# A change to a kernel

A Trainium2 kernel in Tile for eight cores. Each change is traced through the code before it is run; then its result is given, and at the end why.

## The inputs

From the reference program:

~~~python
D_MODEL = 1024
BATCH = 1
SEQ = 128
DEPTH = 1
DEC_BATCH = 1
DEC_SEQ = 256
PAST_LEN = 128
GRID_W = 64
NA_HEADS = 8
NA_HEAD_DIM = 64
NA_WIDTH = NA_HEADS * NA_HEAD_DIM
WIN_H_MAX = 8
WIN_W = 16
COL_BLOCK = 16
COL_SPAN = COL_BLOCK + WIN_W
CTX_Q_BLOCK = 128
FNET_GROUPS = 4
FNET_GROUP_DIM = 64
FNET_WIDTH = FNET_GROUPS * FNET_GROUP_DIM
CONV_WIDTH = 256
CONV_KERNEL = 31
N_BRANCH = 3
IN_COLS = 3 * NA_WIDTH + FNET_WIDTH + 2 * CONV_WIDTH + N_BRANCH * D_MODEL
N_MOD = 6
MOE_GROUPS = 4
EXPERTS_PER_GROUP = 8
N_EXPERTS = MOE_GROUPS * EXPERTS_PER_GROUP
EXPERT_TOPK = 2
EXPERT_HIDDEN = 256
EPS = 1e-6
NEG_INF = -1e30
kernel_name = 'hybrid_na_fnet_conv_hmoe_diffusion_step'
_drawn_inputs = setup_float32
def setup_float32(seed: int = 0) -> dict:
    key = jax.random.key(0)
    ks = iter(jax.random.split(key, 40))
    def nrm(shape, scale):
        return jax.random.normal(next(ks), shape, jnp.float32) * scale
    d = D_MODEL
    return {
        'x_prompt': nrm((BATCH, SEQ, d), 1.0),
        'x_sample': nrm((DEC_BATCH, DEC_SEQ, d), 1.0),
        'cache_k': nrm((DEC_BATCH, DEPTH, NA_HEADS, PAST_LEN, NA_HEAD_DIM), 1.0),
        'cache_v': nrm((DEC_BATCH, DEPTH, NA_HEADS, PAST_LEN, NA_HEAD_DIM), 1.0),
        'c': nrm((DEC_BATCH, d), 1.0),
        'c_ctx': nrm((d,), 1.0),
        'w_mod': nrm((DEPTH, d, N_MOD * d), 0.5 * d ** -0.5),
        'b_mod': nrm((DEPTH, N_MOD * d), 0.02),
        'norm1_g': 1.0 + nrm((DEPTH, d), 0.05),
        'w_in': nrm((DEPTH, d, IN_COLS), d ** -0.5),
        'rpb': nrm((DEPTH, NA_HEADS, 2 * WIN_H_MAX - 1, 2 * WIN_W - 1), 0.1),
        'w_attn_o': nrm((DEPTH, NA_WIDTH, d), NA_WIDTH ** -0.5),
        'w_fnet': nrm((DEPTH, FNET_WIDTH, d), FNET_WIDTH ** -0.5),
        'conv_dw': nrm((DEPTH, CONV_KERNEL, CONV_WIDTH), CONV_KERNEL ** -0.5),
        'conv_b': nrm((DEPTH, CONV_WIDTH), 0.02),
        'conv_ln_g': 1.0 + nrm((DEPTH, CONV_WIDTH), 0.05),
        'conv_ln_b': nrm((DEPTH, CONV_WIDTH), 0.02),
        'w_conv_o': nrm((DEPTH, CONV_WIDTH, d), CONV_WIDTH ** -0.5),
        'w_out': nrm((DEPTH, d, d), d ** -0.5),
        'norm2_g': 1.0 + nrm((DEPTH, d), 0.05),
        'w_group': nrm((DEPTH, d, MOE_GROUPS), d ** -0.5),
        'b_group': nrm((DEPTH, MOE_GROUPS), 0.01),
        'w_router': nrm((DEPTH, d, N_EXPERTS), d ** -0.5),
        'b_router': nrm((DEPTH, N_EXPERTS), 0.01),
        'w1': nrm((DEPTH, N_EXPERTS, d, EXPERT_HIDDEN), d ** -0.5),
        'w3': nrm((DEPTH, N_EXPERTS, d, EXPERT_HIDDEN), d ** -0.5),
        'w2': nrm((DEPTH, N_EXPERTS, EXPERT_HIDDEN, d), EXPERT_HIDDEN ** -0.5),
        'final_g': 1.0 + nrm((d,), 0.05),
    }
def setup_float32(seed=0):
    import zlib
    import numpy as np
    out = dict(_drawn_inputs(seed))
    spreads = {}
    factors = {'cache_k': 3.934,
     'cache_v': 3.151,
     'rpb': 64.0,
     'conv_b': 8.0,
     'conv_ln_g': 6.199,
     'conv_ln_b': 8.0,
     'norm2_g': 2.68,
     'b_group': 8.0,
     'b_router': 8.0}
    for name, (base, spread) in spreads.items():
        noise = np.random.default_rng([zlib.crc32(name.encode()), seed]).standard_normal(out[name].shape)
        drawn = base * np.exp(spread * noise) if base else spread * noise
        out[name] = __import__('jax').numpy.asarray(drawn.astype(out[name].dtype))
    for name, factor in factors.items():
        out[name] = (out[name] * factor).astype(out[name].dtype)
    return out
def setup_inputs():
    return {k: jnp.asarray(v).astype(jnp.bfloat16) for k, v in setup_float32(0).items()}
~~~

## The kernel

This version passes the check below. Parts that the changes do not touch are left out, as marked.

~~~python
import numpy as np
import ml_dtypes
from concourse import mybir
import concourse.bass as bass
BF = mybir.dt.bfloat16
F32 = mybir.dt.float32
HF = mybir.dt.float16
ALU = mybir.AluOpType
ACTF = mybir.ActivationFunctionType
AX = mybir.AxisListType
G8 = [list(range(8))]
ALL = ("core_a", "core_b", "hbm")
EPS = 1e-6
C = 64
def input_shard_spec():
    return {
        "cache_k": (None, None, ALL, None, None),
        "cache_v": (None, None, ALL, None, None),
        "c": (None, ALL),
        "c_ctx": (ALL,),
        "w_mod": (None, ALL, None),
        "rpb": (None, ALL, None, None),
# ... lines 23 to 28 left out
def _constants():
    p = np.arange(128)
    ident = np.eye(128)
# ... lines 32 to 35 left out
    small = np.concatenate([ident, upper, upper + ident, stack, iota1, flip], axis=1)
# ... lines 37 to 52 left out
    return f(small), h(dft), h(d64), f(neg)
def bc(ap, n):
    return bass.AP(ap.tensor, ap.offset, [*[list(d) for d in ap.ap], [0, n]])
def kernel(tc, ins, outs):
    nc = tc.nc
    V, S, P, T, SP = nc.vector, nc.scalar, nc.gpsimd, nc.tensor, nc.sync
# ... lines 59 to 63 left out
    pid = nc.partition_id()
    with tc.tile_pool(name="sb", bufs=1) as sb, tc.tile_pool(name="ps", bufs=8, space=bass.MemoryType.PSUM) as psp:
        share = {
            "hall": "xt", "ry0": "hT", "ht": "junk", "yt0": "junk2", "w2_3": "wmod", "w2_2": "win",
        }
        def st(name, shape, dt=BF):
            return sb.tile(shape, dt, name=name, tag=share.get(name, name))
        def ps():
            return psp.tile([128, 512], F32, name="bank", tag="bank")
        def psh():
            return psp.tile([128, 1024], HF, name="bank", tag="bank")
        def psb():
            return psp.tile([128, 1024], BF, name="bank", tag="bank")
        queue = []
        hold = []
        AFTER = mybir.DependencyInfo(mybir.DependencyClass.Sync, mybir.DependencyReason.DATA)
        def ld(out, in_, depth=4, small=False):
            i = SP.dma_start(out=out, in_=in_)
            if small:
                return
            if hold:
                tc.add_manual_dep(i.ins, hold.pop().ins.name, AFTER)
            if len(queue) >= depth:
                tc.add_manual_dep(i.ins, queue[-depth].ins.name, AFTER)
            queue.append(i)
# ... lines 89 to 91 left out
        S.dma_start(out=cc_raw[:, 0:1], in_=ins["c_ctx"][:].rearrange("(p o) -> p o", o=1))
        S.dma_start(out=cc_raw[:, 1:2], in_=ins["c"][0].rearrange("(p o) -> p o", o=1))
# ... lines 94 to 97 left out
        ones1k = st("ones1k", [128, 1])
# ... lines 99 to 101 left out
        wmod = st("wmod", [128, 6144])
        for h in range(2):
            SP.dma_start(out=wmod[:, 1024 * h:1024 * h + 1024], in_=ins["w_mod"][0][:, 1024 * h:1024 * h + 1024])
        xt = st("xt", [128, 3, 1024])
        xs_v = ins["x_sample"][0].rearrange("(j p) d -> j p d", p=128)
        SP.dma_start(out=xt[:, 0, :], in_=ins["x_prompt"][0])
        SP.dma_start(out=xt[:, 1, :], in_=xs_v[0])
        SP.dma_start(out=xt[:, 2, :], in_=xs_v[1])
        small = st("small", [128, 608])
        S.dma_start(out=small[:], in_=small_d[:, :])
        ident, upper, upperi, stack, iota1, flip = (small[:, 0:128], small[:, 128:256], small[:, 256:384], small[:, 384:416], small[:, 416:480], small[:, 480:608])
        vecs = st("vecs", [56, 128])
        S.dma_start(out=vecs[0:48, :], in_=ins["b_mod"][0].rearrange("(b p) -> b p", p=128))
        S.dma_start(out=vecs[48:56, :], in_=ins["norm1_g"][0].rearrange("(b p) -> b p", p=128))
        win = st("win", [128, 8, 256])
        w_in = ins["w_in"][0]
        def load_win(lo, n, off):
            SP.dma_start(out=win[:, :, lo:lo + n], in_=w_in[:, bass.ds(off, n)].rearrange("(k p) n -> p k n", p=128))
        wac = st("wac", [128, 8, 64])
        SP.dma_start(out=wac[:, :, 0:32], in_=w_in[:, bass.ds(pid * 32 + 1792, 32)].rearrange("(k p) n -> p k n", p=128))
        SP.dma_start(out=wac[:, :, 32:64], in_=w_in[:, bass.ds(pid * 32 + 2048, 32)].rearrange("(k p) n -> p k n", p=128))
# ... lines 123 to 126 left out
        SP.dma_start(out=cdw[0:31, :], in_=ins["conv_dw"][0])
        ck = st("ck", [128, 64])
        SP.dma_start(out=ck[:], in_=ins["cache_k"][0, 0, 0])
        braw = st("braw", [64, 7, 64])
        rp = ins["rpb"][:, :, :, :]
        SP.dma_start(out=braw[:], in_=bass.AP(rp.tensor, rp.offset + 4 * 31 - 48, [[1, 64], [31, 7], [1, 64]]))
        neg = st("neg", [64, 64])
        SP.dma_start(out=neg[:], in_=neg_d[:, :])
# ... lines 135 to 137 left out
        SP.dma_start(out=vctx[:], in_=ins["cache_v"][0, 0, 0])
# ... lines 139 to 143 left out
        d64 = st("d64", [64, 64], HF)
        ld(d64[:], d64_d[bass.ds(pid % 2, 1), :, :].rearrange("o a b -> (o a) b"), small=True)
        lnv = st("lnv", [20, 128])
        lnl = ((0, 8, ins["norm2_g"][0]), (8, 16, ins["final_g"][:]), (16, 18, ins["conv_ln_g"][0]), (18, 20, ins["conv_ln_b"][0]))
        for h in range(2, 6):
            lo, hi, v = lnl[h - 2]
            ld(lnv[lo:hi, :], v.rearrange("(b p) -> b p", p=128), small=True)
            ld(wmod[:, 1024 * h:1024 * h + 1024], ins["w_mod"][0][:, 1024 * h:1024 * h + 1024])
        wgt = st("wgt", [128, 8, 384])
        for m in range(3):
            for h in range(2):
                ld(wgt[:, 4 * h:4 * h + 4, 128 * m:128 * m + 128], w_in[512 * h:512 * h + 512, bass.ds(pid * 128 + 2304 + 1024 * m, 128)].rearrange("(k p) n -> p k n", p=128))
        xo = st("xo", [48, 1024])
        wfc = st("wfc", [128, 4, 128])
        wo = st("wo", [128, 4, 128])
        wout = st("wout", [128, 1024])
        wr = st("wr", [128, 8, 36])
        rb = st("rb", [48, 36])
        cols = bass.ds(pid * 128, 128)
        for k in range(2):
            ld(wfc[:, k, :], ins["w_fnet"][0][:, cols].rearrange("(r k i) d -> k r i d", r=8, k=2)[k], small=True)
        w13 = [st(f"w13_{e}", [128, 8, 512]) for e in range(4)]
        quarters = []
        for e in range(4):
            for h in range(2):
                for lo, w in ((0, "w1"), (256, "w3")):
                    quarters.append((w13[e][:, 4 * h:4 * h + 4, lo:lo + 256], ins[w][0, e][512 * h:512 * h + 512].rearrange("(k p) f -> p k f", p=128)))
        def load_w13(n):
            for _ in range(n):
                ld(*quarters.pop(0))
        for k in range(4):
            ld(wo[:, k, :], ins["w_attn_o"][0][:, cols].rearrange("(r k i) d -> k r i d", r=8, k=4)[k], small=True)
        ld(wfc[:, 2:4, :], ins["w_conv_o"][0][:, cols].rearrange("(k p) d -> p k d", p=128), small=True)
        ld(wout[:], ins["w_out"][0][cols, :])
        load_w13(2)
        ld(xo[0:16, :], ins["x_prompt"][0][bass.ds(pid * 16, 16), :], small=True)
        ld(xo[16:48, :], ins["x_sample"][0].rearrange("(j p) d -> j p d", p=128)[:, bass.ds(pid * 16, 16), :], small=True)
        ld(wr[:, :, 0:4], ins["w_group"][0].rearrange("(k p) n -> p k n", p=128), small=True)
        ld(wr[:, :, 4:36], ins["w_router"][0].rearrange("(k p) n -> p k n", p=128), small=True)
        load_w13(1)
        ld(rb[:, 0:4], bass.AP(ins["b_group"][0].tensor, 0, [[0, 48], [1, 4]]), small=True)
        ld(rb[:, 4:36], bass.AP(ins["b_router"][0].tensor, 0, [[0, 48], [1, 32]]), small=True)
        load_w13(2)
        blk = {}
        def open_block(dsts):
            blk["ctx"] = tc.collective(replica_groups=G8, shared_outs=dsts, sems=len(dsts))
            blk["cc"] = blk["ctx"].__enter__()
            blk["sems"] = list(blk["cc"].sems)
        def close_block():
            blk["ctx"].__exit__(None, None, None)
        def send(dst, src, sizes, **kw):
            r = blk["sems"].pop(0)
            inc = blk["cc"].remote_dma_broadcast_einops(dst, src, remote_sem=r, sizes=sizes or None, **kw)
            blk["cc"].wait_inc(r, inc, acquire=[dst])
        def gather(dst, src, pat, **sizes):
            send(dst, src, sizes, repeat=pat)
        def a2a(dst, src, pat, **sizes):
            send(dst, src, sizes, rearrange=pat)
        jsi = lambda ap: ap.rearrange("p (j s i) -> p j s i", j=3, s=8)
        own = lambda ap: ap.rearrange("p s (j i) -> p j s i", j=3)
        r8 = lambda t: t[:, 0:384].rearrange("p (k t) -> p k t", k=8)
        r4 = lambda t: t[:, 0:192].rearrange("p (k t) -> p k t", k=4)
        rm1 = st("rm1", [128, 8, 32], F32)
        rf = st("rf", [128, 2, 384], HF)
        rz = st("rz", [128, 3, 256], HF)
        ro = st("ro", [128, 4, 384], HF)
        rm2 = st("rm2", [128, 8, 64], F32)
        rkv = st("rkv", [128, 8, 128])
        rws = [st(f"rw{h}", [128, 8, 192], HF) for h in range(2)]
        open_block([rm1[:], rz[:], rf[:], ro[:], rm2[:], rws[0][:], rws[1][:]])
# ... lines 214 to 216 left out
        P.memset(zs[:], 0.0)
        def warm(n, dep=None, w=256):
            d = wz[:] if dep is None else dep
            t = ps()
            for _ in range(n):
                T.matmul(t[0:1, 0:w], lhsT=d[:, 0:1], rhs=wz[0:d.shape[0], 0:w], start=True, stop=True)
# ... lines 223 to 225 left out
        sc = st("sc", [128, 2], HF)
# ... lines 227 to 237 left out
        junk = st("junk", [128, 1024])
        junk2 = st("junk2", [128, 1024])
        rstd = st("rstd", [128, 3], F32)
        identh = st("identh", [128, 128], HF)
        xh = st("xh", [128, 3, 1024], HF)
        def rstd_x(j):
            c1 = slice(j, j + 1)
            V.tensor_scalar(out=rstd[:, c1], in0=ss[:, c1], scalar1=1.0 / 1024, scalar2=EPS, op0=ALU.mult, op1=ALU.add)
            P.tensor_tensor(out=rstd[:, c1], in0=rstd[:, c1], in1=mhalf[:, c1], op=ALU.pow)
        def scale_x(j):
            V.tensor_scalar(out=xh[:, j, :], in0=xt[:, j, :], scalar1=rstd[:, j:j + 1], scalar2=None, op0=ALU.mult)
        V.scalar_tensor_tensor(out=junk2[:], in0=xt[:, 0, :], scalar=1.0, in1=xt[:, 0, :], op0=ALU.mult, op1=ALU.mult, accum_out=ss[:, 0:1])
# ... lines 250 to 252 left out
        V.scalar_tensor_tensor(out=junk2[:, 0:512], in0=xt[:, 2, 512:1024], scalar=1.0, in1=xt[:, 2, 512:1024], op0=ALU.mult, op1=ALU.mult, accum_out=ss[:, 2:3])
# ... lines 254 to 256 left out
        V.tensor_tensor(out=ss[:, 2:3], in0=ss[:, 2:3], in1=ss2[:], op=ALU.add)
# ... lines 258 to 262 left out
        bmod, g1 = vc[:, 0:48], vc[:, 48:56]
        md = st("md", [128, 32], F32)
        V.tensor_reduce(out=md[:], in_=rm1[:].rearrange("p r f -> p f r"), axis=AX.X, op=ALU.add)
        scale_x(1)
        mdb = st("mdb", [128, 16, 2], F32)
        V.tensor_tensor(out=mdb[:], in0=md[:].rearrange("p (b c) -> p b c", c=2), in1=bc(bmod[:, 0:16], 2), op=ALU.add)
        scale_x(2)
        A1 = st("A1", [128, 8, 2], F32)
        V.scalar_tensor_tensor(out=A1[:], in0=mdb[:, 8:16, :], scalar=1.0, in1=bc(g1, 2), op0=ALU.add, op1=ALU.mult)
        hT = st("hT", [128, 8, 384], HF)
# ... lines 273 to 275 left out
        for kt in range(8):
# ... lines 277 to 280 left out
        def hmod(kt, c, sl, x):
            if kt >= 5:
                S.activation(hT[:, kt, sl], x, ACTF.Identity, bias=mdb[:, kt, c:c + 1], scale=A1[:, kt, c:c + 1])
            else:
                V.tensor_scalar(out=hT[:, kt, sl], in0=x, scalar1=A1[:, kt, c:c + 1], scalar2=mdb[:, kt, c:c + 1], op0=ALU.mult, op1=ALU.add)
        for kt in korder:
# ... lines 287 to 292 left out
        for kt in korder:
# ... lines 294 to 300 left out
        for n, kt in enumerate(korder):
# ... lines 302 to 306 left out
        for n, kt in enumerate(korder):
# ... lines 308 to 325 left out
        V.scalar_tensor_tensor(out=zall[:], in0=tg[:], scalar=1.0, in1=pa[0:32, 0:384], op0=ALU.add, op1=ALU.mult)
# ... lines 327 to 332 left out
        def vu(j):
            lo = 64 if j == 0 else 128
            t = ps()
            for kt in range(8):
                T.matmul(t[:, 0:256 - lo], lhsT=hT[:, kt, 128 * j:128 * j + 128], rhs=win[:, kt, lo:256], start=kt == 0, stop=kt == 7)
            pvu.append(t)
# ... lines 339 to 348 left out
        rs = st("rs", [128, 3], F32)
# ... lines 350 to 366 left out
        szt = st("szt", [128, 96], HF)
        V.tensor_copy(szt[:], pzt[:, 0:96])
        gather(rz[:], szt[:], "R p (j c) -> S p j (R c)", j=3)
        vu(1)
        vu(2)
        kv0 = st("kv0", [128, 128])
        v0 = st("v0", [128, 64], HF)
        vtok = st("vtok", [128, 2, 64], HF)
        uf = st("uf", [128, 3, 64], HF)
        V.tensor_copy(uf[:, 0, :], pvu[0][:, 128:192])
        S.copy(v0[:], pvu[0][:, 64:128])
        def norm(j):
            n = 128 if j == 0 else 384
            V.reciprocal(rs[:, j:j + 1], sm[:, j:j + 1])
            V.tensor_scalar(out=pn[:, j, 0:n], in0=pe[:, j, 0:n], scalar1=rs[:, j:j + 1], scalar2=None, op0=ALU.mult)
# ... lines 382 to 400 left out
        tf = st("tf", [64, 2, 384], HF)
        V.tensor_scalar(out=tf[:, :, 128:384], in0=pf2[0:64, 0:512].rearrange("p (a b) -> p a b", a=2), scalar1=1.0 / 128, scalar2=None, op0=ALU.mult)
        S.activation(tf[:, :, 0:128], pf[0:64, 0:256].rearrange("p (a b) -> p a b", a=2), ACTF.Copy, scale=1.0 / np.sqrt(128 * 64))
        sg = st("sg", [128, 3, 384], HF)
        def gate(m):
            pgt = ps()
            for kt in range(8):
                T.matmul(pgt[:, 0:384], lhsT=wgt[:, kt, 128 * m:128 * m + 128], rhs=hT[:, kt, :], start=kt == 0, stop=kt == 7)
            S.activation(sg[:, m, :], pgt[:, 0:384], ACTF.Tanh, scale=0.5)
        pln = psb()
        T.transpose(pln[:, 0:20], lnv[:], ident[0:20, 0:20])
        lnh = st("lnh", [128, 4], F32)
# ... lines 413 to 415 left out
        g2, gf = vc2[:, 0:8], vc2[:, 8:16]
# ... lines 417 to 422 left out
            V.bn_aggr(out=zmv[:, j, :], in_=zst[:, j, :])
        V.tensor_scalar(out=zr[:], in0=zmv[:, :, 1], scalar1=EPS, scalar2=None, op0=ALU.add)
        P.tensor_tensor(out=zr[:], in0=zr[:], in1=mhalf[:], op=ALU.pow)
        po = ps()
        vk = [vtok[:, 0, :], vtok[:, 1, :], vctx[:]]
        for j in (1, 2):
            for k in range(3):
                T.matmul(po[0:64, 128 * j:128 * j + 128], lhsT=vk[k], rhs=pTs[:, pslots[(j, k)], :], start=k == 0, stop=k == 2)
        T.matmul(po[0:64, 0:128], lhsT=v0[:], rhs=pTs[:, pslots[(0, 0)], :], start=True, stop=True)
        so = st("so", [64, 384], HF)
        S.copy(so[:], po[0:64, 0:384])
        gather(ro[:], so[:], "R (k i) t -> S (R i) k t", i=16)
        pz = ps()
        T.matmul(pz[0:32, 0:384], lhsT=d64[:, 0:32], rhs=tf[:, 0, :], start=True, stop=False)
        T.matmul(pz[0:32, 0:384], lhsT=d64[:, 32:64], rhs=tf[:, 1, :], start=False, stop=True)
        sf = st("sf", [32, 384], HF)
        S.copy(sf[:], pz[0:32, 0:384])
        gather(rf[:], sf[:], "R (k i) t -> S (R i) k t", i=16)
        gate(0)
        gate(1)
        def proj(w, k0, nk, rhs):
            t = ps()
            for k in range(nk):
                T.matmul(t[:, 0:384], lhsT=w[:, k0 + k, :], rhs=rhs[:, k, :], start=k == 0, stop=k == nk - 1)
            return t
        def gated(m, pr):
            t = st(f"mg{m}", [128, 384], HF)
            V.scalar_tensor_tensor(out=t[:], in0=sg[:, m, :], scalar=1.0, in1=pr[:, 0:384], op0=ALU.add, op1=ALU.mult)
            return t
# ... lines 452 to 455 left out
        for k in range(2):
            for j in range(3):
                T.transpose(pzb[k][:, 128 * j:128 * j + 128], zc[:, j, 128 * k:128 * k + 128], identh[:])
        pof = proj(wfc, 0, 2, rf)
        zh = st("zh", [128, 2, 384], HF)
        zt = st("zt", [128, 2, 384], HF)
        zn = st("zn", [128, 2, 384], HF)
        def zlin(k):
            V.tensor_scalar(out=zh[:, k, :], in0=pzb[k][:, 0:384], scalar1=lnh[:, k:k + 1], scalar2=lnh[:, 2 + k:3 + k], op0=ALU.mult, op1=ALU.add)
        def ztanh(k):
            S.activation(zt[:, k, :], pzb[k][:, 0:384], ACTF.Tanh, bias=lnh[:, 2 + k:3 + k], scale=lnh[:, k:k + 1])
        ztanh(0)
        zlin(1)
        ztanh(1)
        zlin(0)
        mg1 = gated(1, pof)
        gate(2)
        for k in (0, 1):
            V.scalar_tensor_tensor(out=zn[:, k, :], in0=zt[:, k, :], scalar=1.0, in1=zh[:, k, :], op0=ALU.add, op1=ALU.mult)
        poa = proj(wo, 0, 4, ro)
        poc = proj(wfc, 2, 2, zn)
        mg0 = gated(0, poa)
        V.tensor_tensor(out=mg0[:], in0=mg0[:], in1=mg1[:], op=ALU.add)
        pm2 = ps()
        for b in range(16, 48):
            T.matmul(pm2[:, 2 * (b - 16):2 * (b - 16) + 2], lhsT=wmod[:, 128 * b:128 * b + 128], rhs=sc[:], start=True, stop=True)
        m2 = st("m2", [128, 64], F32)
        S.activation(m2[:], pm2[:, 0:64], ACTF.Copy, scale=0.5)
        gather(rm2[:], m2[:], "R p f -> S p R f")
        mg2 = gated(2, poc)
        mg = st("mg", [128, 384], HF)
        V.tensor_tensor(out=mg[:], in0=mg2[:], in1=mg0[:], op=ALU.add)
# ... lines 488 to 494 left out
                if d1 == 0:
                    evict = evict_
            a2a(rws[h][:], sw[:].rearrange("p s d t -> p s (d t)"), "R p S f -> S p R f")
        md2 = st("md2", [128, 64], F32)
        V.tensor_reduce(out=md2[:], in_=rm2[:].rearrange("p r f -> p f r"), axis=AX.X, op=ALU.add)
        mdb2 = st("mdb2", [128, 32, 2], F32)
        V.tensor_tensor(out=mdb2[:], in0=md2[:].rearrange("p (b c) -> p b c", c=2), in1=bc(bmod[:, 16:48], 2), op=ALU.add)
        A2 = st("A2", [128, 8, 2], F32)
        V.scalar_tensor_tensor(out=A2[:], in0=mdb2[:, 16:24, :], scalar=1.0, in1=bc(g2, 2), op0=ALU.add, op1=ALU.mult)
        S.copy(kv0[:], pvu[0][:, 0:128])
        close_block()
        iotah = st("iotah", [128, C], HF)
        V.tensor_copy(iotah[:], iota1)
        hold.append(evict)
        warm(12, mg[:])
        load_w13(9)
        pxo = psb()
        for kt in range(8):
            T.transpose(pxo[:, 48 * kt:48 * kt + 48], xo[:, 128 * kt:128 * kt + 128], ident[0:48, 0:48])
        def expand(name, src, dt=F32, f=1.0):
            t = st(name, [128, 8, 48], dt)
            S.activation(t[:, :, 0:16], bc(src[:, :, 0], 16), ACTF.Copy, scale=f)
            S.activation(t[:, :, 16:48], bc(src[:, :, 1], 32), ACTF.Copy, scale=f)
            return t
        B2x = expand("B2x", mdb2[:, 8:16, :], HF)
        xoT = st("xoT", [128, 8, 48])
        S.copy(xoT[:], pxo[:, 0:384].rearrange("p (k t) -> p k t", k=8))
        M2x = expand("M2x", mdb2[:, 0:8, :], f=0.5)
        A2x = expand("A2x", A2[:])
        pB = psh()
        for kt in range(8):
            T.transpose(pB[0:48, 128 * kt:128 * kt + 128], B2x[:, kt, :], identh[:])
        prb = ps()
        for kt in range(8):
# ... lines 529 to 532 left out
        V.tensor_tensor(out=rbt[:], in0=prb[0:48, 0:36], in1=rb[:], op=ALU.add)
        x2 = st("x2", [128, 8, 48], F32)
        xa = st("xa", [128, 8, 48], HF)
        sq2 = st("sq2", [128, 8, 48])
# ... lines 537 to 539 left out
        pys = []
        for h in range(2):
            py = ps()
            pys.append(py)
            for r in range(8):
                T.matmul(py[:, 0:192], lhsT=identh[:], rhs=rws[h][:, r, :], start=r == 0, stop=r == 7)
        for h in range(2):
            sl = slice(4 * h, 4 * h + 4)
            V.tensor_tensor(out=x2[:, sl], in0=r4(pys[h]), in1=M2x[:, sl], op=ALU.mult)
            V.tensor_tensor(out=x2[:, sl], in0=x2[:, sl], in1=xoT[:, sl], op=ALU.add)
            S.activation(sq2[:, sl], x2[:, sl], ACTF.Square)
            V.tensor_tensor(out=xa[:, sl], in0=x2[:, sl], in1=A2x[:, sl], op=ALU.mult)
            for kt in range(4 * h, 4 * h + 4):
                T.matmul(pss2[0:48, 0:1], lhsT=sq2[:, kt, :], rhs=ones1k[:], start=kt == 0, stop=kt == 7)
            for kt in range(4 * h, 4 * h + 4):
                T.matmul(plg[0:48, 0:36], lhsT=xa[:, kt, :], rhs=wr[:, kt, :], start=kt == 0, stop=kt == 7)
            for kt in range(4 * h, 4 * h + 4):
                T.transpose(pht[0:48, 128 * kt:128 * kt + 128], xa[:, kt, :], identh[:])
        def rstd_from(name, t, n=48):
            r = st(name, [n, 1], F32)
            V.tensor_scalar(out=r[:], in0=t[0:n, 0:1], scalar1=EPS, scalar2=None, op0=ALU.add)
            P.tensor_tensor(out=r[:], in0=r[:], in1=mhalf[0:n, 0:1], op=ALU.pow)
            return r
        r2 = rstd_from("r2", pss2)
        call = st("call", [128, 3, 4], F32)
        mem = st("mem", [128, 3, 4], HF)
        hall = st("hall", [128, 2, 3, 512], HF)
        rys = [st("ry0", [128, 8, 256]), st("ry1", [128, 8, 128])]
        yalls = [st("yall0", [128, 2, 1024]), st("yall1", [128, 1, 1024])]
        open_block([mem[:], hall[:, 0], call[:], hall[:, 1], rys[0][:], rys[1][:], yalls[0][:], yalls[1][:], rkv[:]])
        warm(22, xa[:, 7, :])
        lg = st("lg", [48, 36], F32)
        V.scalar_tensor_tensor(out=lg[:], in0=plg[0:48, 0:36], scalar=r2[:], in1=rbt[:], op0=ALU.mult, op1=ALU.add)
        ht = st("ht", [48, 1024], HF)
# ... lines 574 to 576 left out
        V.tensor_reduce(out=gm[:, 0:1], in_=lg[:, 0:4], axis=AX.X, op=ALU.max)
        oh = st("oh", [48, 4], F32)
        V.tensor_scalar(out=oh[:], in0=lg[:, 0:4], scalar1=gm[:, 0:1], scalar2=-1e30, op0=ALU.is_lt, op1=ALU.mult)
        elm = st("elm", [48, 32], F32)
        V.tensor_tensor(out=elm[:].rearrange("p (a b) -> p a b", a=4), in0=lg[:, 4:36].rearrange("p (a b) -> p a b", a=4), in1=bc(oh[:], 8), op=ALU.add)
        mx = st("mx", [48, 8], F32)
        V.max(out=mx[:], in_=elm[:])
        msk = st("msk", [48, 32], HF)
        V.tensor_scalar(out=msk[:], in0=elm[:], scalar1=mx[:, 1:2], scalar2=None, op0=ALU.is_ge)
        a2a(mem[:], msk[:].rearrange("p (s f) -> p s f", s=8), "R (j i) S f -> S (R i) j f", i=16)
        V.tensor_tensor(out=ht[:, 0:512], in0=ht[:, 0:512], in1=B2t[:, 0:512], op=ALU.add)
# ... lines 588 to 591 left out
        V.tensor_scalar(out=nm1[:], in0=mx[:, 0:1], scalar1=-1.0, scalar2=None, op0=ALU.mult)
        V.tensor_scalar(out=gm[:, 1:2], in0=gm[:, 0:1], scalar1=-1.0, scalar2=None, op0=ALU.mult)
# ... lines 594 to 600 left out
        V.scalar_tensor_tensor(out=cbm[:], in0=msk[:], scalar=1.0, in1=ex[:], op0=ALU.mult, op1=ALU.mult, accum_out=s2[:])
        V.tensor_tensor(out=s2[:], in0=s2[:], in1=sgm[:], op=ALU.mult)
# ... lines 603 to 617 left out
        V.scalar_tensor_tensor(out=pos[:], in0=ppos[:, 0:12], scalar=1.0, in1=mem[:].rearrange("p a b -> p (a b)"), op0=ALU.add, op1=ALU.mult)
# ... lines 619 to 622 left out
        def pairview(t, pr):
            a = t if isinstance(t, bass.AP) else t[:]
            return bass.AP(a.tensor, a.offset + 2 * pr, [list(a.ap[0]), [4, 3], [1, 2], [0, C]])
# ... lines 626 to 629 left out
        V.tensor_scalar(out=comb[:], in0=cbm[:], scalar1=s2[:], scalar2=None, op0=ALU.mult)
# ... lines 631 to 643 left out
        def up(pr, ph, dts):
            for dt in dts:
                for eo in range(2):
                    T.matmul(ph[64 * eo:64 * eo + 64, :], lhsT=xg[:, pr, dt, 64 * eo:64 * eo + 64], rhs=w13[2 * pr + eo][:, dt, :], start=dt == 0, stop=dt == 7)
        def silu(pr, ph):
            tt = st(f"tt{pr}", [128, 256], F32)
            hg = st(f"hg{pr}", [128, 256], F32)
            hid = st(f"hid{pr}", [128, 256])
            S.activation(tt[:], ph[:, 0:256], ACTF.Tanh, scale=0.5)
            V.scalar_tensor_tensor(out=hg[:], in0=tt[:], scalar=1.0, in1=ph[:, 0:256], op0=ALU.add, op1=ALU.mult)
            V.scalar_tensor_tensor(out=hid[:], in0=hg[:], scalar=0.5, in1=ph[:, 256:512], op0=ALU.mult, op1=ALU.mult)
            return hid
        def hid_t(pr, hid):
            hdT = st(f"hdT{pr}", [128, 2, 128])
            pt = psb()
            for k in range(2):
                T.transpose(pt[:, 128 * k:128 * k + 128], hid[:, 128 * k:128 * k + 128], ident)
            S.copy(hdT[:], pt[:, 0:256].rearrange("p (a b) -> p a b", a=2))
            return hdT
        ysb = st("ysb", [128, 2, 1024])
        def down(pr, hdT):
            for hf in range(2):
                t = ps()
                for k in range(2):
                    for eo in range(2):
                        T.matmul(t[64 * eo:64 * eo + 64, :], lhsT=hdT[:, k, 64 * eo:64 * eo + 64], rhs=w2[2 * pr + eo][:, k, 512 * hf:512 * hf + 512], start=k == 0, stop=k == 1)
                (S.copy if hf or pr == 0 else V.tensor_copy)(ysb[:, pr, 512 * hf:512 * hf + 512], t[:])
        PIECES = ((0, 2), (2, 3))
        sys = [st(f"sy{q}", [128, 8, 8, 16 * (hi - lo)]) for q, (lo, hi) in enumerate(PIECES)]
        accs = {}
        def scatter(q, pr, dts=range(8)):
            lo, hi = PIECES[q]
            n = 128 * (hi - lo)
            per = 512 // n
            if q not in accs:
                accs[q] = [ps() for _ in range(8 // per)]
            for dt in dts:
                c = n * (dt % per)
                T.matmul(accs[q][dt // per][:, c:c + n], lhsT=ysb[:, pr, 128 * dt:128 * dt + 128], rhs=swT[:, pr, :, lo:hi, :].rearrange("p r j i -> p r (j i)"), start=pr == 0 and dt % per == 0, stop=pr == 1, skip_group_check=True)
            if pr == 1 and dts[-1] == 7:
                for b, t in enumerate(accs[q]):
                    o = sys[q][:, :, per * b:per * b + per, :].rearrange("p s d t -> p d s t")
                    (S.copy if b % 2 else V.tensor_copy)(o, t[:].rearrange("p (d s t) -> p d s t", d=per, s=8))
                a2a(rys[q][:], sys[q][:].rearrange("p s d t -> p s (d t)"), "R p S f -> S p R f")
        M5x = expand("M5x", mdb2[:, 24:32, :])
# ... lines 689 to 700 left out
        SP.dma_start(out=outs[2][0, 0].rearrange("h (a b) d -> (h a) b d", a=16), in_=rkv[:, :, 0:64])
        SP.dma_start(out=outs[3][0, 0].rearrange("h (a b) d -> (h a) b d", a=16), in_=rkv[:, :, 64:128])
        up(1, ph1, range(6, 8))
        hid1 = silu(1, ph1)
        down(0, hd0)
        hd1 = hid_t(1, hid1)
        scatter(0, 0, range(4))
        down(1, hd1)
        scatter(0, 0, range(4, 8))
        scatter(0, 1)
        scatter(1, 0)
        scatter(1, 1)
        x3 = st("x3", [128, 8, 48], F32)
        yg = st("yg", [128, 8, 48], HF)
        sq3 = st("sq3", [128, 8, 48])
        ytok = outs[1][0].rearrange("(j p) d -> j p d", p=128)
        paccs = []
        for q, (lo, hi) in enumerate(PIECES):
            n = 16 * (hi - lo)
            pacc = ps()
            paccs.append(pacc)
            for r in range(8):
                T.matmul(pacc[:, 0:8 * n], lhsT=ident, rhs=rys[q][:, r, :], start=r == 0, stop=r == 7)
        for q, (lo, hi) in enumerate(PIECES):
            sl = slice(16 * lo, 16 * hi)
            n = 16 * (hi - lo)
            pacc = paccs[q]
            V.tensor_tensor(out=x3[:, :, sl], in0=pacc[:, 0:8 * n].rearrange("p (d t) -> p d t", d=8), in1=M5x[:, :, sl], op=ALU.mult)
            V.tensor_tensor(out=x3[:, :, sl], in0=x3[:, :, sl], in1=x2[:, :, sl], op=ALU.add)
            S.activation(sq3[:, :, sl], x3[:, :, sl], ACTF.Square)
            V.tensor_tensor(out=yg[:, :, sl], in0=x3[:, :, sl], in1=bc(gf, n), op=ALU.mult)
            pss3 = ps()
            for kt in range(8):
                T.matmul(pss3[0:n, 0:1], lhsT=sq3[:, kt, sl], rhs=ones1k[:], start=kt == 0, stop=kt == 7)
            r3 = rstd_from(f"r3_{q}", pss3, n)
            yt = st(f"yt{q}", [n, 1024])
            pyts = [psh(), psh()]
            for kt in range(8):
                T.transpose(pyts[kt // 4][0:n, 128 * (kt % 4):128 * (kt % 4) + 128], yg[:, kt, sl], identh[:])
            V.tensor_scalar(out=yt[:, 0:512], in0=pyts[0][0:n, 0:512], scalar1=r3[:], scalar2=None, op0=ALU.mult)
            S.activation(yt[:, 512:1024], pyts[1][0:n, 0:512], ACTF.Copy, scale=r3[:])
            gather(yalls[q][:], yt[:], "R (j i) f -> S (R i) j f", i=16)
        SP.dma_start(out=outs[0][0], in_=yalls[0][:, 0, :])
        S.dma_start(out=ytok[0], in_=yalls[0][:, 1, :])
        SP.dma_start(out=ytok[1][:, 0:512], in_=yalls[1][:, 0, 0:512])
        S.dma_start(out=ytok[1][:, 512:1024], in_=yalls[1][:, 0, 512:1024])
        close_block()
        order.__exit__(None, None, None)
~~~

## The check

Each version is built for the chip and then run in the instruction-level simulator with its race detector on. The run must end, and the outputs must be finite and agree with the reference within bounds. A version can fail by a data race, a semaphore race, a deadlock, NaN or inf, wrong values, a read of memory that it has not written, or a refusal by the build. The simulator fills memory that was never written with NaN and refuses most reads of bytes that still belong to an earlier tile. Tile gives a tile its slot at its first write; tiles of one tag take their slots in the order in which the code first writes them, while other ready work may be reordered; a deadlock over slots is found when the kernel is built.

## Change 1, to the kernel above

~~~diff
--- before.py
+++ after.py
@@ -64,7 +64,7 @@
     pid = nc.partition_id()
     with tc.tile_pool(name="sb", bufs=1) as sb, tc.tile_pool(name="ps", bufs=8, space=bass.MemoryType.PSUM) as psp:
         share = {
-            "hall": "xt", "ry0": "hT", "ht": "junk", "yt0": "junk2", "w2_3": "wmod", "w2_2": "win",
+            "hall": "xt", "ry0": "hT", "ht": "junk", "w2_3": "wmod", "w2_2": "win",
         }
         def st(name, shape, dt=BF):
             return sb.tile(shape, dt, name=name, tag=share.get(name, name))
@@ -144,15 +144,7 @@
         d64 = st("d64", [64, 64], HF)
         ld(d64[:], d64_d[bass.ds(pid % 2, 1), :, :].rearrange("o a b -> (o a) b"), small=True)
         lnv = st("lnv", [20, 128])
-        lnl = ((0, 8, ins["norm2_g"][0]), (8, 16, ins["final_g"][:]), (16, 18, ins["conv_ln_g"][0]), (18, 20, ins["conv_ln_b"][0]))
-        for h in range(2, 6):
-            lo, hi, v = lnl[h - 2]
-            ld(lnv[lo:hi, :], v.rearrange("(b p) -> b p", p=128), small=True)
-            ld(wmod[:, 1024 * h:1024 * h + 1024], ins["w_mod"][0][:, 1024 * h:1024 * h + 1024])
         wgt = st("wgt", [128, 8, 384])
-        for m in range(3):
-            for h in range(2):
-                ld(wgt[:, 4 * h:4 * h + 4, 128 * m:128 * m + 128], w_in[512 * h:512 * h + 512, bass.ds(pid * 128 + 2304 + 1024 * m, 128)].rearrange("(k p) n -> p k n", p=128))
         xo = st("xo", [48, 1024])
         wfc = st("wfc", [128, 4, 128])
         wo = st("wo", [128, 4, 128])
@@ -160,8 +152,6 @@
         wr = st("wr", [128, 8, 36])
         rb = st("rb", [48, 36])
         cols = bass.ds(pid * 128, 128)
-        for k in range(2):
-            ld(wfc[:, k, :], ins["w_fnet"][0][:, cols].rearrange("(r k i) d -> k r i d", r=8, k=2)[k], small=True)
         w13 = [st(f"w13_{e}", [128, 8, 512]) for e in range(4)]
         quarters = []
         for e in range(4):
@@ -171,16 +161,30 @@
         def load_w13(n):
             for _ in range(n):
                 ld(*quarters.pop(0))
+        def load_wgt(m, h):
+            ld(wgt[:, 4 * h:4 * h + 4, 128 * m:128 * m + 128], w_in[512 * h:512 * h + 512, bass.ds(pid * 128 + 2304 + 1024 * m, 128)].rearrange("(k p) n -> p k n", p=128))
+        for h in range(2):
+            load_wgt(0, h)
+        lnl = ((0, 8, ins["norm2_g"][0]), (8, 16, ins["final_g"][:]), (16, 18, ins["conv_ln_g"][0]), (18, 20, ins["conv_ln_b"][0]))
+        for h in range(2, 6):
+            lo, hi, v = lnl[h - 2]
+            ld(wmod[:, 1024 * h:1024 * h + 1024], ins["w_mod"][0][:, 1024 * h:1024 * h + 1024])
+            ld(lnv[lo:hi, :], v.rearrange("(b p) -> b p", p=128), small=True)
+        load_wgt(1, 0)
+        ld(xo[0:16, :], ins["x_prompt"][0][bass.ds(pid * 16, 16), :], small=True)
+        load_wgt(1, 1)
+        ld(xo[16:48, :], ins["x_sample"][0].rearrange("(j p) d -> j p d", p=128)[:, bass.ds(pid * 16, 16), :], small=True)
+        load_wgt(2, 0)
+        ld(wr[:, :, 0:4], ins["w_group"][0].rearrange("(k p) n -> p k n", p=128), small=True)
+        load_wgt(2, 1)
+        ld(wr[:, :, 4:36], ins["w_router"][0].rearrange("(k p) n -> p k n", p=128), small=True)
+        for k in range(2):
+            ld(wfc[:, k, :], ins["w_fnet"][0][:, cols].rearrange("(r k i) d -> k r i d", r=8, k=2)[k], small=True)
         for k in range(4):
             ld(wo[:, k, :], ins["w_attn_o"][0][:, cols].rearrange("(r k i) d -> k r i d", r=8, k=4)[k], small=True)
         ld(wfc[:, 2:4, :], ins["w_conv_o"][0][:, cols].rearrange("(k p) d -> p k d", p=128), small=True)
         ld(wout[:], ins["w_out"][0][cols, :])
         load_w13(2)
-        ld(xo[0:16, :], ins["x_prompt"][0][bass.ds(pid * 16, 16), :], small=True)
-        ld(xo[16:48, :], ins["x_sample"][0].rearrange("(j p) d -> j p d", p=128)[:, bass.ds(pid * 16, 16), :], small=True)
-        ld(wr[:, :, 0:4], ins["w_group"][0].rearrange("(k p) n -> p k n", p=128), small=True)
-        ld(wr[:, :, 4:36], ins["w_router"][0].rearrange("(k p) n -> p k n", p=128), small=True)
-        load_w13(1)
         ld(rb[:, 0:4], bass.AP(ins["b_group"][0].tensor, 0, [[0, 48], [1, 4]]), small=True)
         ld(rb[:, 4:36], bass.AP(ins["b_router"][0].tensor, 0, [[0, 48], [1, 32]]), small=True)
         load_w13(2)
@@ -207,7 +211,7 @@
         rf = st("rf", [128, 2, 384], HF)
         rz = st("rz", [128, 3, 256], HF)
         ro = st("ro", [128, 4, 384], HF)
-        rm2 = st("rm2", [128, 8, 64], F32)
+        rm2 = st("rm2", [128, 8, 64], HF)
         rkv = st("rkv", [128, 8, 128])
         rws = [st(f"rw{h}", [128, 8, 192], HF) for h in range(2)]
         open_block([rm1[:], rz[:], rf[:], ro[:], rm2[:], rws[0][:], rws[1][:]])
@@ -367,8 +371,18 @@
         szt = st("szt", [128, 96], HF)
         V.tensor_copy(szt[:], pzt[:, 0:96])
         gather(rz[:], szt[:], "R p (j c) -> S p j (R c)", j=3)
+        sg = st("sg", [128, 3, 384], HF)
+        pgs = {}
+        def gate(m, kts=range(8)):
+            if m not in pgs:
+                pgs[m] = ps()
+            for kt in kts:
+                T.matmul(pgs[m][:, 0:384], lhsT=wgt[:, kt, 128 * m:128 * m + 128], rhs=hT[:, kt, :], start=kt == 0, stop=kt == 7)
+            if kts[-1] == 7:
+                S.activation(sg[:, m, :], pgs[m][:, 0:384], ACTF.Tanh, scale=0.5)
         vu(1)
         vu(2)
+        gate(0, range(3))
         kv0 = st("kv0", [128, 128])
         v0 = st("v0", [128, 64], HF)
         vtok = st("vtok", [128, 2, 64], HF)
@@ -401,12 +415,6 @@
         tf = st("tf", [64, 2, 384], HF)
         V.tensor_scalar(out=tf[:, :, 128:384], in0=pf2[0:64, 0:512].rearrange("p (a b) -> p a b", a=2), scalar1=1.0 / 128, scalar2=None, op0=ALU.mult)
         S.activation(tf[:, :, 0:128], pf[0:64, 0:256].rearrange("p (a b) -> p a b", a=2), ACTF.Copy, scale=1.0 / np.sqrt(128 * 64))
-        sg = st("sg", [128, 3, 384], HF)
-        def gate(m):
-            pgt = ps()
-            for kt in range(8):
-                T.matmul(pgt[:, 0:384], lhsT=wgt[:, kt, 128 * m:128 * m + 128], rhs=hT[:, kt, :], start=kt == 0, stop=kt == 7)
-            S.activation(sg[:, m, :], pgt[:, 0:384], ACTF.Tanh, scale=0.5)
         pln = psb()
         T.transpose(pln[:, 0:20], lnv[:], ident[0:20, 0:20])
         lnh = st("lnh", [128, 4], F32)
@@ -423,27 +431,43 @@
             V.bn_aggr(out=zmv[:, j, :], in_=zst[:, j, :])
         V.tensor_scalar(out=zr[:], in0=zmv[:, :, 1], scalar1=EPS, scalar2=None, op0=ALU.add)
         P.tensor_tensor(out=zr[:], in0=zr[:], in1=mhalf[:], op=ALU.pow)
+        pm2 = ps()
+        def mod2(bs):
+            for b in bs:
+                T.matmul(pm2[:, 2 * (b - 16):2 * (b - 16) + 2], lhsT=wmod[:, 128 * b:128 * b + 128], rhs=sc[:], start=True, stop=True)
+        m2 = st("m2", [128, 64], HF)
         po = ps()
         vk = [vtok[:, 0, :], vtok[:, 1, :], vctx[:]]
+        mod2(range(16, 26))
         for j in (1, 2):
             for k in range(3):
                 T.matmul(po[0:64, 128 * j:128 * j + 128], lhsT=vk[k], rhs=pTs[:, pslots[(j, k)], :], start=k == 0, stop=k == 2)
+            if j == 1:
+                mod2(range(26, 38))
         T.matmul(po[0:64, 0:128], lhsT=v0[:], rhs=pTs[:, pslots[(0, 0)], :], start=True, stop=True)
+        mod2(range(38, 48))
         so = st("so", [64, 384], HF)
         S.copy(so[:], po[0:64, 0:384])
         gather(ro[:], so[:], "R (k i) t -> S (R i) k t", i=16)
+        S.activation(m2[:], pm2[:, 0:64], ACTF.Copy, scale=0.5)
+        gather(rm2[:], m2[:], "R p f -> S p R f")
         pz = ps()
         T.matmul(pz[0:32, 0:384], lhsT=d64[:, 0:32], rhs=tf[:, 0, :], start=True, stop=False)
         T.matmul(pz[0:32, 0:384], lhsT=d64[:, 32:64], rhs=tf[:, 1, :], start=False, stop=True)
         sf = st("sf", [32, 384], HF)
         S.copy(sf[:], pz[0:32, 0:384])
         gather(rf[:], sf[:], "R (k i) t -> S (R i) k t", i=16)
-        gate(0)
-        gate(1)
+        gate(0, range(3, 8))
+        gate(1, range(4))
         def proj(w, k0, nk, rhs):
             t = ps()
             for k in range(nk):
                 T.matmul(t[:, 0:384], lhsT=w[:, k0 + k, :], rhs=rhs[:, k, :], start=k == 0, stop=k == nk - 1)
+            return t
+        def expand(name, src, dt=F32, f=1.0):
+            t = st(name, [128, 8, 48], dt)
+            S.activation(t[:, :, 0:16], bc(src[:, :, 0], 16), ACTF.Copy, scale=f)
+            S.activation(t[:, :, 16:48], bc(src[:, :, 1], 32), ACTF.Copy, scale=f)
             return t
         def gated(m, pr):
             t = st(f"mg{m}", [128, 384], HF)
@@ -456,7 +480,9 @@
         for k in range(2):
             for j in range(3):
                 T.transpose(pzb[k][:, 128 * j:128 * j + 128], zc[:, j, 128 * k:128 * k + 128], identh[:])
+        gate(1, range(4, 8))
         pof = proj(wfc, 0, 2, rf)
+        poa = proj(wo, 0, 4, ro)
         zh = st("zh", [128, 2, 384], HF)
         zt = st("zt", [128, 2, 384], HF)
         zn = st("zn", [128, 2, 384], HF)
@@ -468,20 +494,28 @@
         zlin(1)
         ztanh(1)
         zlin(0)
-        mg1 = gated(1, pof)
-        gate(2)
         for k in (0, 1):
             V.scalar_tensor_tensor(out=zn[:, k, :], in0=zt[:, k, :], scalar=1.0, in1=zh[:, k, :], op0=ALU.add, op1=ALU.mult)
-        poa = proj(wo, 0, 4, ro)
+        gate(2)
         poc = proj(wfc, 2, 2, zn)
+        pxo = psb()
+        for kt in range(8):
+            T.transpose(pxo[:, 48 * kt:48 * kt + 48], xo[:, 128 * kt:128 * kt + 128], ident[0:48, 0:48])
+        pmd = ps()
+        for r in range(8):
+            T.matmul(pmd[:, 0:64], lhsT=identh[:], rhs=rm2[:, r, :], start=r == 0, stop=r == 7)
+        mdb2 = st("mdb2", [128, 32, 2], F32)
+        V.tensor_tensor(out=mdb2[:], in0=pmd[:, 0:64].rearrange("p (b c) -> p b c", c=2), in1=bc(bmod[:, 16:48], 2), op=ALU.add)
+        A2 = st("A2", [128, 8, 2], F32)
+        V.scalar_tensor_tensor(out=A2[:], in0=mdb2[:, 16:24, :], scalar=1.0, in1=bc(g2, 2), op0=ALU.add, op1=ALU.mult)
+        mg1 = gated(1, pof)
         mg0 = gated(0, poa)
         V.tensor_tensor(out=mg0[:], in0=mg0[:], in1=mg1[:], op=ALU.add)
-        pm2 = ps()
-        for b in range(16, 48):
-            T.matmul(pm2[:, 2 * (b - 16):2 * (b - 16) + 2], lhsT=wmod[:, 128 * b:128 * b + 128], rhs=sc[:], start=True, stop=True)
-        m2 = st("m2", [128, 64], F32)
-        S.activation(m2[:], pm2[:, 0:64], ACTF.Copy, scale=0.5)
-        gather(rm2[:], m2[:], "R p f -> S p R f")
+        xoT = st("xoT", [128, 8, 48])
+        S.copy(xoT[:], pxo[:, 0:384].rearrange("p (k t) -> p k t", k=8))
+        B2x = expand("B2x", mdb2[:, 8:16, :], HF)
+        M2x = expand("M2x", mdb2[:, 0:8, :], f=0.5)
+        A2x = expand("A2x", A2[:])
         mg2 = gated(2, poc)
         mg = st("mg", [128, 384], HF)
         V.tensor_tensor(out=mg[:], in0=mg2[:], in1=mg0[:], op=ALU.add)
@@ -495,12 +529,6 @@
                 if d1 == 0:
                     evict = evict_
             a2a(rws[h][:], sw[:].rearrange("p s d t -> p s (d t)"), "R p S f -> S p R f")
-        md2 = st("md2", [128, 64], F32)
-        V.tensor_reduce(out=md2[:], in_=rm2[:].rearrange("p r f -> p f r"), axis=AX.X, op=ALU.add)
-        mdb2 = st("mdb2", [128, 32, 2], F32)
-        V.tensor_tensor(out=mdb2[:], in0=md2[:].rearrange("p (b c) -> p b c", c=2), in1=bc(bmod[:, 16:48], 2), op=ALU.add)
-        A2 = st("A2", [128, 8, 2], F32)
-        V.scalar_tensor_tensor(out=A2[:], in0=mdb2[:, 16:24, :], scalar=1.0, in1=bc(g2, 2), op0=ALU.add, op1=ALU.mult)
         S.copy(kv0[:], pvu[0][:, 0:128])
         close_block()
         iotah = st("iotah", [128, C], HF)
@@ -508,19 +536,6 @@
         hold.append(evict)
         warm(12, mg[:])
         load_w13(9)
-        pxo = psb()
-        for kt in range(8):
-            T.transpose(pxo[:, 48 * kt:48 * kt + 48], xo[:, 128 * kt:128 * kt + 128], ident[0:48, 0:48])
-        def expand(name, src, dt=F32, f=1.0):
-            t = st(name, [128, 8, 48], dt)
-            S.activation(t[:, :, 0:16], bc(src[:, :, 0], 16), ACTF.Copy, scale=f)
-            S.activation(t[:, :, 16:48], bc(src[:, :, 1], 32), ACTF.Copy, scale=f)
-            return t
-        B2x = expand("B2x", mdb2[:, 8:16, :], HF)
-        xoT = st("xoT", [128, 8, 48])
-        S.copy(xoT[:], pxo[:, 0:384].rearrange("p (k t) -> p k t", k=8))
-        M2x = expand("M2x", mdb2[:, 0:8, :], f=0.5)
-        A2x = expand("A2x", A2[:])
         pB = psh()
         for kt in range(8):
             T.transpose(pB[0:48, 128 * kt:128 * kt + 128], B2x[:, kt, :], identh[:])
@@ -543,12 +558,15 @@
             pys.append(py)
             for r in range(8):
                 T.matmul(py[:, 0:192], lhsT=identh[:], rhs=rws[h][:, r, :], start=r == 0, stop=r == 7)
+        hs = [slice(0, 4), slice(4, 8)]
         for h in range(2):
-            sl = slice(4 * h, 4 * h + 4)
-            V.tensor_tensor(out=x2[:, sl], in0=r4(pys[h]), in1=M2x[:, sl], op=ALU.mult)
-            V.tensor_tensor(out=x2[:, sl], in0=x2[:, sl], in1=xoT[:, sl], op=ALU.add)
-            S.activation(sq2[:, sl], x2[:, sl], ACTF.Square)
-            V.tensor_tensor(out=xa[:, sl], in0=x2[:, sl], in1=A2x[:, sl], op=ALU.mult)
+            V.tensor_tensor(out=x2[:, hs[h]], in0=r4(pys[h]), in1=M2x[:, hs[h]], op=ALU.mult)
+        for h in range(2):
+            V.tensor_tensor(out=x2[:, hs[h]], in0=x2[:, hs[h]], in1=xoT[:, hs[h]], op=ALU.add)
+            S.activation(sq2[:, hs[h]], x2[:, hs[h]], ACTF.Square)
+        for h in range(2):
+            V.tensor_tensor(out=xa[:, hs[h]], in0=x2[:, hs[h]], in1=A2x[:, hs[h]], op=ALU.mult)
+        for h in range(2):
             for kt in range(4 * h, 4 * h + 4):
                 T.matmul(pss2[0:48, 0:1], lhsT=sq2[:, kt, :], rhs=ones1k[:], start=kt == 0, stop=kt == 7)
             for kt in range(4 * h, 4 * h + 4):
@@ -564,9 +582,9 @@
         call = st("call", [128, 3, 4], F32)
         mem = st("mem", [128, 3, 4], HF)
         hall = st("hall", [128, 2, 3, 512], HF)
-        rys = [st("ry0", [128, 8, 256]), st("ry1", [128, 8, 128])]
-        yalls = [st("yall0", [128, 2, 1024]), st("yall1", [128, 1, 1024])]
-        open_block([mem[:], hall[:, 0], call[:], hall[:, 1], rys[0][:], rys[1][:], yalls[0][:], yalls[1][:], rkv[:]])
+        rys = [st(f"ry{q}", [128, 8, 128]) for q in range(3)]
+        yalls = [st(f"yall{q}", [128, 1, 1024]) for q in range(3)]
+        open_block([mem[:], hall[:, 0], call[:], hall[:, 1], *[t[:] for t in rys], *[t[:] for t in yalls], rkv[:]])
         warm(22, xa[:, 7, :])
         lg = st("lg", [48, 36], F32)
         V.scalar_tensor_tensor(out=lg[:], in0=plg[0:48, 0:36], scalar=r2[:], in1=rbt[:], op0=ALU.mult, op1=ALU.add)
@@ -668,7 +686,7 @@
                     for eo in range(2):
                         T.matmul(t[64 * eo:64 * eo + 64, :], lhsT=hdT[:, k, 64 * eo:64 * eo + 64], rhs=w2[2 * pr + eo][:, k, 512 * hf:512 * hf + 512], start=k == 0, stop=k == 1)
                 (S.copy if hf or pr == 0 else V.tensor_copy)(ysb[:, pr, 512 * hf:512 * hf + 512], t[:])
-        PIECES = ((0, 2), (2, 3))
+        PIECES = ((0, 1), (1, 2), (2, 3))
         sys = [st(f"sy{q}", [128, 8, 8, 16 * (hi - lo)]) for q, (lo, hi) in enumerate(PIECES)]
         accs = {}
         def scatter(q, pr, dts=range(8)):
@@ -704,45 +722,69 @@
         hid1 = silu(1, ph1)
         down(0, hd0)
         hd1 = hid_t(1, hid1)
-        scatter(0, 0, range(4))
+        for q in range(3):
+            scatter(q, 0, range(4))
         down(1, hd1)
-        scatter(0, 0, range(4, 8))
-        scatter(0, 1)
-        scatter(1, 0)
-        scatter(1, 1)
+        for q in range(3):
+            scatter(q, 0, range(4, 8))
+        for q in range(3):
+            scatter(q, 1)
         x3 = st("x3", [128, 8, 48], F32)
         yg = st("yg", [128, 8, 48], HF)
         sq3 = st("sq3", [128, 8, 48])
         ytok = outs[1][0].rearrange("(j p) d -> j p d", p=128)
-        paccs = []
-        for q, (lo, hi) in enumerate(PIECES):
-            n = 16 * (hi - lo)
-            pacc = ps()
-            paccs.append(pacc)
+        paccs, psss, pyts, r3s = {}, {}, {}, {}
+        yts = [st(f"yt{q}", [16, 1024]) for q in range(3)]
+        sls = [slice(16 * q, 16 * q + 16) for q in range(3)]
+        def gsum(q):
+            paccs[q] = ps()
             for r in range(8):
-                T.matmul(pacc[:, 0:8 * n], lhsT=ident, rhs=rys[q][:, r, :], start=r == 0, stop=r == 7)
-        for q, (lo, hi) in enumerate(PIECES):
-            sl = slice(16 * lo, 16 * hi)
-            n = 16 * (hi - lo)
-            pacc = paccs[q]
-            V.tensor_tensor(out=x3[:, :, sl], in0=pacc[:, 0:8 * n].rearrange("p (d t) -> p d t", d=8), in1=M5x[:, :, sl], op=ALU.mult)
+                T.matmul(paccs[q][:, 0:128], lhsT=ident, rhs=rys[q][:, r, :], start=r == 0, stop=r == 7)
+        def resid(q):
+            sl = sls[q]
+            V.tensor_tensor(out=x3[:, :, sl], in0=paccs[q][:, 0:128].rearrange("p (d t) -> p d t", d=8), in1=M5x[:, :, sl], op=ALU.mult)
             V.tensor_tensor(out=x3[:, :, sl], in0=x3[:, :, sl], in1=x2[:, :, sl], op=ALU.add)
             S.activation(sq3[:, :, sl], x3[:, :, sl], ACTF.Square)
-            V.tensor_tensor(out=yg[:, :, sl], in0=x3[:, :, sl], in1=bc(gf, n), op=ALU.mult)
-            pss3 = ps()
+        def gain(q):
+            V.tensor_tensor(out=yg[:, :, sls[q]], in0=x3[:, :, sls[q]], in1=bc(gf, 16), op=ALU.mult)
+        def stats(q):
+            psss[q] = ps()
             for kt in range(8):
-                T.matmul(pss3[0:n, 0:1], lhsT=sq3[:, kt, sl], rhs=ones1k[:], start=kt == 0, stop=kt == 7)
-            r3 = rstd_from(f"r3_{q}", pss3, n)
-            yt = st(f"yt{q}", [n, 1024])
-            pyts = [psh(), psh()]
+                T.matmul(psss[q][0:16, 0:1], lhsT=sq3[:, kt, sls[q]], rhs=ones1k[:], start=kt == 0, stop=kt == 7)
+        def turn(q):
+            pyts[q] = [psh(), psh()]
             for kt in range(8):
-                T.transpose(pyts[kt // 4][0:n, 128 * (kt % 4):128 * (kt % 4) + 128], yg[:, kt, sl], identh[:])
-            V.tensor_scalar(out=yt[:, 0:512], in0=pyts[0][0:n, 0:512], scalar1=r3[:], scalar2=None, op0=ALU.mult)
-            S.activation(yt[:, 512:1024], pyts[1][0:n, 0:512], ACTF.Copy, scale=r3[:])
-            gather(yalls[q][:], yt[:], "R (j i) f -> S (R i) j f", i=16)
+                T.transpose(pyts[q][kt // 4][0:16, 128 * (kt % 4):128 * (kt % 4) + 128], yg[:, kt, sls[q]], identh[:])
+        def finish(q):
+            V.tensor_scalar(out=yts[q][:, 0:512], in0=pyts[q][0][0:16, 0:512], scalar1=r3s[q][:], scalar2=None, op0=ALU.mult)
+            S.activation(yts[q][:, 512:1024], pyts[q][1][0:16, 0:512], ACTF.Copy, scale=r3s[q][:])
+            gather(yalls[q][:, 0, :], yts[q][:], "R i f -> S (R i) f")
+        def rs(q):
+            r3s[q] = rstd_from(f"r3_{q}", psss[q], 16)
+        gsum(0)
+        resid(0)
+        gain(0)
+        gsum(1)
+        resid(1)
+        stats(0)
+        rs(0)
+        gain(1)
+        turn(0)
+        gsum(2)
+        finish(0)
+        resid(2)
+        stats(1)
+        rs(1)
+        gain(2)
+        turn(1)
+        finish(1)
+        stats(2)
+        rs(2)
+        turn(2)
+        finish(2)
         SP.dma_start(out=outs[0][0], in_=yalls[0][:, 0, :])
-        S.dma_start(out=ytok[0], in_=yalls[0][:, 1, :])
-        SP.dma_start(out=ytok[1][:, 0:512], in_=yalls[1][:, 0, 0:512])
-        S.dma_start(out=ytok[1][:, 512:1024], in_=yalls[1][:, 0, 512:1024])
+        S.dma_start(out=ytok[0], in_=yalls[1][:, 0, :])
+        SP.dma_start(out=ytok[1][:, 0:512], in_=yalls[2][:, 0, 0:512])
+        S.dma_start(out=ytok[1][:, 512:1024], in_=yalls[2][:, 0, 512:1024])
         close_block()
         order.__exit__(None, None, None)
~~~

### Trace

1. The diff, in order.
   - `share` drops `"yt0": "junk2"`.
   - The loads of `wgt`, `wmod`, `lnv`, `xo`, `wr` and `wfc` are reordered, and one `load_w13(1)` goes.
   - `rm2` and `m2` become fp16.
   - `gate` may be split, holding its bank in `pgs`.
   - `mod2` and the `rm2` gather move ahead of `pz`. `pmd` sums `rm2` on TensorE in place of `md2`.
   - `expand`, `pxo`, `xoT`, `B2x`, `M2x`, `A2x` move up. The `x2` loops are regrouped.
   - `rys`, `yalls`, `sys`, `yts` become three pieces of 16 tokens, and the tail is pipelined.

2. Loads. `wmod` still gets columns 2048 to 6143 for h = 2..5, and `lnv` gets rows 0:8, 8:16, 16:18, 18:20. `wgt` gets (0,0), (0,1), (1,0), (1,1), (2,0), (2,1), all six blocks. `xo` rows 0:16 and 16:48, `wr` columns 0:4 and 4:36, and `wfc` k = 0, 1 and 2:4 remain. Every load precedes its readers in the code, so Tile sees the write before the read.

3. Does the removed `load_w13(1)` leave a quarter unloaded? `quarters` has 4 x 2 x 2 = 16 entries. The printed calls took 2 + 1 + 2 + 9 = 14 before and take 2 + 2 + 9 = 13 now. The earlier kernel reads all of `w13`, so its last two quarters are popped on a line left out. Whether that call drains the list or names a fixed two is not printed. A fixed two would leave the `w3` half of `w13[3][:, 4:8, 256:512]` unwritten, read by `up(1, ...)`. This stays an open risk, and no printed line decides it.

4. Split gates. `gate(0, range(3))` starts with kt = 0 and `start=True`; kt = 1, 2 accumulate. `gate(0, range(3, 8))` continues in `pgs[0]`, kt = 7 has `stop=True`, and the tanh is issued only because `kts[-1] == 7`. `gate(1, range(4))` and `gate(1, range(4, 8))` do the same. Can another start clear the open group? The Trainium skill's PSUM page says `first_mm` clears one bank's bits in the written quadrants; `pgs[0]` is a whole-bank tile of its own, so the intervening groups are in other banks.

5. Do held banks exhaust the eight slots? `pvu[0]` is held until the `kv0` copy. Around `po` the printed holders are `pvu[0]`, `pgs[0]`, `pm2`, `po`, then `pz`: five. Later come `pzb` (two), `pgs[1]`, `pof`, `poa`, `pgs[2]`, `poc`; with `pvu[0]` that is eight at most. `pgs[1]` and `pgs[2]` leave by their tanh, and `pzb` by `ztanh` and `zlin`, none of which needs a later bank. At `pmd` the unavoidable holders are `pvu[0]`, `pof`, `poa`, `poc`, so a slot for it exists. `mdb2` then precedes `gated(1, pof)` on VectorE, but `pmd` needs only `rm2`, already sent. The softmax banks of lines 339 to 400 are left out; the printed lines show no cycle.

6. `mod2` covers b = 16..25, 26..37 (after j = 1) and 38..47. Columns run 0:2, 20:22, and last 62:64, so `pm2[:, 0:64]` is full before the copy. Each matmul starts and stops by itself; a later start clears bits and leaves the earlier columns' data.

7. `pmd` uses `identh` and `rm2` in fp16, r = 0 start, r = 7 stop, with an fp32 sum in PSUM. The gather has `m2[:]` fp16 to `rm2[:]` fp16, with no cast, and `send` waits with `acquire=[dst]` ahead of the reader. `mdb2` takes one PSUM input and one `bmod` input, legal on VectorE. Fp16 rounding of modulation partials is small against bf16 inputs.

8. Moved readers. `g2` exists from `vc2` before `A2`; `bmod`, `identh`, `xo` are ready. `expand` is defined before its first call. `md2` has no printed reader left.

9. Semaphores. The first block has seven destinations and seven sends: `rm1`, `rz`, `ro`, `rm2`, `rf`, two `rws`. The second lists 4 + 3 + 3 + 1 = 11, for `mem`, two halls, `call`, three `rys`, three `yalls`, `rkv`. One pop per send, in the same order on every core.

10. Scatter. n = 128, so per = 4 and each piece has two banks. For q = 0, dt 0 has `start=True` in the first bank and dt 4 in the second; pr = 1 adds. With all three open, three banks are live when `down(1, hd1)` passes its two through quickly, as they are freed by copies into `ysb`; the dt 4..7 calls after it make the three six. Eviction views 512 = 4 x 8 x 16, and `b` = 0, 1 fill `sys` 0:4 and 4:8. `gsum(0)` follows all six in PE order and has two spare slots.

11. Tail. At `gsum(2)`, `pyts[0]` holds two banks; `paccs[0]`, `paccs[1]` and `psss[0]` are freed by VectorE work issued earlier. `finish(0)` frees the pair, and q = 1, 2 repeat that. `x3` slices 0:16, 16:32, 32:48 are each written before use. Outputs read `yalls[0]`, `[1]`, `[2]` whole.

12. Does `def rs(q)` break `norm`, which reads the tile `rs`? The rebind runs only in the tail, after `pTs` has been consumed, so `norm` has already been called with the tile.

13. Space. `ry0` in tag `hT` shrinks to 2048 of 6144 bytes. New are one `ry` (2048), two `yt` slots (4096) and a small `r3_2`; `rm2`, `m2` and `md2` give back 1024 + 128 + 256. Growth is about 4.7 KiB; the total cannot be formed from the print, and the printed tiles lie well below the usable 208 KiB.

14. Weighing: no certain fault appears in the printed lines. The riskiest new access is the `rm2` read by `pmd`, closed by the acquiring wait in `send`. The largest doubt is the unseen last `load_w13` call; next come unseen banks. The forecast is a pass, with a read of unwritten `w13` as the leading alternative.

Verdict before the run: it passes the check (chance of passing: 66 in 100).

### Result

The version read memory that it had not written, or went out of bounds.

~~~text
concourse.bass_interp.WorkerFailure: Worker process crashed during simulation: 1 (exit code 1), 2 (exit code 1), 3 (exit code 1), 4 (exit code 1), 6 (exit code 1), 8 (exit code 1)
Worker 1 raised RuntimeError: Attempt to read data for sbuf tensor w13_3_170 (id: 36) accessed memory that's partially uninitialized
(The other workers' errors are in this exception's `raised`, and on stderr.)
~~~

## Trying a fix

Step 3 of the trace names this fault. The message's `w13_3_170` is a `w13[3]` tile, and "partially uninitialized" fits a missing last quarter, `w13[3][:, 4:8, 256:512]`. Likely the left-out call pops a fixed two. The repair must supply the removed pop.

~~~diff
--- before.py
+++ after.py
@@ -185,5 +185,5 @@
         ld(wfc[:, 2:4, :], ins["w_conv_o"][0][:, cols].rearrange("(k p) d -> p k d", p=128), small=True)
         ld(wout[:], ins["w_out"][0][cols, :])
-        load_w13(2)
+        load_w13(3)
         ld(rb[:, 0:4], bass.AP(ins["b_group"][0].tensor, 0, [[0, 48], [1, 4]]), small=True)
         ld(rb[:, 4:36], bass.AP(ins["b_router"][0].tensor, 0, [[0, 48], [1, 32]]), small=True)
~~~

The printed calls pop 3 + 2 + 9 = 14 quarters again, as in the passing kernel, so the left-out code meets the same two remaining entries and cannot pop an empty list. No tile or byte is added, and `w13` shares no tag in `share`. One more load in the chain moves later ones only. The remaining risk is a race or wrong value in the regrouped tail that the early stop hid. Chance of passing: 88 in 100.

The patched version passed the check.

The run confirms that one more pop in `load_w13(3)` suffices; it was not run on a chip. The patch cures the fault. The try guessed at left-out code, "pops a fixed two"; a call that drained the list would have left no gap, so the two runs bear the guess out. Given up is only the removal of one early quarter load, now ahead of the `rb` loads. The code also offers `load_w13(9)`, raised by one.

## Why change 1 failed

The rule, that memory never written may as a rule not be read, comes with the check, whose simulator fills such memory with NaN. In the kernel before the change the printed and unprinted pops together emptied `quarters`, so each block had its load ahead of `up(1, ...)`. Tile orders a read after the writes that the code holds; it supplies none that is missing. A chip would be harmed too (not run): by the code, those `w3` weights of the fourth local expert never arrive, and whatever SBUF held enters `ph[64:128, 256:512]` and then `hid`.

The trace in hindsight. Step 3 had the fault in hand, but closed with "no printed line decides it", and the last step ranked the fault below a pass. That forecast needed the unseen call to drain the list, for which the trace gave no support. The printed helper is `load_w13(n)` with `for _ in range(n)`, and the printed calls pass literal counts. The diff prints no change to an unseen call, so a fixed two was the far likelier reading, and 13 + 2 = 15 falls one short of 16.

Step 2 checked the other moved loads and left `w13` to step 3. Step 5 saw no cycle over the banks, with part of the code left out, and that held: a deadlock over slots is found when the kernel is built, this version got as far as the simulator, and the patched version, which allocates the same banks, passed.

To carry over. When a change moves or removes calls that pop a shared list a literal number of times, add up the pops before and after: if the passing version empties the list and the new total is smaller, the last entry is never loaded.
